# A change to a kernel

A Trainium2 kernel in raw Bass. Each change is traced through the code before it is run; then its result is given, and at the end why.

## The inputs

From the reference program:

~~~python
D_MODEL = 1024
BATCH = 1
SEQ = 256
DEPTH = 1
SSD_INNER = D_MODEL
SSD_HEAD_DIM = 64
SSD_HEADS = SSD_INNER // SSD_HEAD_DIM
SSD_GROUPS = 4
SSD_STATE = 128
SSD_CHUNK = 128
SSD_CONV = 4
SSD_BC = SSD_GROUPS * SSD_STATE
SSD_CONV_CH = SSD_INNER + 2 * SSD_BC
DT_MIN = 0.001
DT_MAX = 0.1
ATT_HEAD_DIM = 64
ATT_HEADS = D_MODEL // 128
ATT_INNER = ATT_HEADS * ATT_HEAD_DIM
Q_BLOCK = 128
N_GROUPS = 4
EXPERTS_PER_GROUP = 4
N_EXPERTS = N_GROUPS * EXPERTS_PER_GROUP
TOP_K = 2
EXPERT_FF = D_MODEL // 2
IN_SIZES = (SSD_INNER, SSD_CONV_CH, SSD_HEADS, ATT_INNER, ATT_INNER, ATT_INNER, ATT_HEADS, D_MODEL, D_MODEL)
N_IN = sum(IN_SIZES)
N_MOD = 6
DEEPNORM_ALPHA = (2 * DEPTH) ** 0.25
DEEPNORM_BETA = (8 * DEPTH) ** -0.25
LN_EPS = 1e-5
DEPTH_2 = 2
HEAD_DIM = 64
ROPE_THETA = 10000.0
NORM_EPS = 1e-6
QUERY_BLOCK = 128
N_MEM = 256
SWA_HEADS = 8
SWA_KV_HEADS = 2
SWA_WINDOW = 128
NSA_HEADS = 8
NSA_KV_GROUPS = 2
NSA_CMP_BLOCK = 32
NSA_CMP_STRIDE = 16
NSA_SEL_BLOCK = 64
def setup_inputs(seed=0):
    out = dict(first_inputs(seed))
    for name, value in second_inputs(seed + 1).items():
        if name != "x":
            out[name + "_2"] = value
    return out
def setup_inputs(seed=0):
    import zlib
    import numpy as np
    out = dict(_drawn_inputs(seed))
    spreads = {}
    factors = {'b_mod': 3.553,
     'conv_b': 5.441,
     'd_skip': 3.688,
     'ssd_norm_w': 4.55,
     'b_router_group': 6.046,
     'b_router_expert': 8.0,
     'swa_sinks_2': 3.651,
     'nsa_pe_k_2': 8.0,
     'mla_q_norm_2': 3.851,
     'norm_xattn_2': 3.464}
    for name, (base, spread) in spreads.items():
        noise = np.random.default_rng([zlib.crc32(name.encode()), seed]).standard_normal(out[name].shape)
        drawn = base * np.exp(spread * noise) if base else spread * noise
        out[name] = jnp.asarray(drawn.astype(out[name].dtype))
    for name, factor in factors.items():
        out[name] = (out[name] * factor).astype(out[name].dtype)
    return out
~~~

## The kernel

This version passes the check below. Parts that the changes do not touch are left out, as marked.

~~~python
from contextlib import ExitStack
import numpy as np
import concourse.bass as bass
from concourse import mybir
F32 = mybir.dt.float32
F32R = mybir.dt.float32r
I32 = mybir.dt.int32
ALU = mybir.AluOpType
ACT = mybir.ActivationFunctionType
AX_X = mybir.AxisListType.X
P = 128
SEQ = 256
TB = SEQ // P
D = 1024
KD = D // P
HALF = 512
LN_EPS = 1e-5
RMS_EPS = 1e-6
# ... lines 19 to 28 left out
FF = D // 2
KF = FF // P
# ... lines 31 to 35 left out
LAYERS = 2
HEADS, HD = 8, 64
# ... lines 38 to 40 left out
MLA_Q, MLA_KV, MLA_QK, MLA_ROPE = 384, 256, 96, 32
XH, XD = 4, 128
D_FF = 2816
KFF = D_FF // P
# ... lines 45 to 50 left out
SLOTS = 3
SLOT = KD * HALF
G_MIX, G_XATTN, G_MEM, G_FFN, G_QN, G_KVN, G_PEK, G_PEV, G_END = (
    int(v) for v in np.cumsum([0, KD, KD, KD, KD, MLA_Q // P, MLA_KV // P, 16, 16]))
class Bank:
    def __init__(self, ap, full, free, given=0):
        self.ap, self.full, self.free, self.given = ap, full, free, given
        self.start, self.per, self.uses, self.total = {}, {}, {}, given
    def begin(self, part, per_round):
        self.part, self.start[part], self.per[part], self.uses[part] = part, self.total, per_round, {}
    def turn(self, name, rnd=0):
# ... lines 62 to 69 left out
    def nth(self, part, name, rnd=0):
        return self.start[part] + rnd * self.per[part] + self.uses[part][rnd if part == "layer" else 0].index(name) + 1
class Steps:
    def __init__(self, eng, sem):
        self.eng, self.sem, self.base, self.n, self.rnd, self.per = eng, sem, 0, 0, 0, 0
    def begin(self, rnd, per):
        self.n, self.rnd, self.per = 0, rnd, per
    def done(self, ins):
        ins.then_inc(self.sem, 1)
        self.n += 1
    def settle(self):
        self.eng.wait_ge(self.sem, self.base + self.rnd * self.per + self.n)
# ... lines 82 to 84 left out
        self.n, self.rnd, self.per = 0, 0, 0
class Named:
    def __init__(self, sem, **parts):
        self.sem, self.parts, self.start, total = sem, {}, {}, 0
        for part, (rounds, names) in parts.items():
# ... lines 90 to 92 left out
    def at(self, part, name, rnd=0):
        names = self.parts[part]
        if isinstance(names, tuple):
            return self.start[part] + rnd * len(names[0]) + names[rnd].index(name) + 1
        return self.start[part] + rnd * len(names) + names.index(name) + 1
MOD_CHUNKS = [f"mod{i}" for i in range(6 * D // HALF)]
MOD_FIRST = [MOD_CHUNKS[i] for i in (2, 0, 3, 1)]
MOD_SUMMED = [8, 9, 10, 11, 4]
FIRST_CHUNKS = (MOD_FIRST + ["xbc0", "dtf"] + [f"xbc{i}" for i in range(1, 4)] + ["q", "k", "v", "z0", "z1", "ga0", "ga1", "mod8", "gs0", "mod9", "mod10", "att",
                "mod11", "gs1", "mod4", "mod5", "so0", "so1", "o0", "o1", "mod6", "mod7"])
# ... lines 103 to 109 stand in the diff
CMP_STEPS = [("cmp", 0, qb) for qb in range(TB)]
SEL_STEPS = [("sel", pp, qb) for pp in range(2) for qb in range(TB)]
WIN_STEPS = [("win", pp, qb) for pp in range(2) for qb in range(TB)]
MLA_STEPS = [("mla", pp, qb) for pp in range(2) for qb in range(TB)]
X_STEPS = [("x", pp, qb) for pp in range(2) for qb in range(TB)]
# ... lines 115 to 121 left out
    done = sum(GATE_PARTS_AT[:n])
    return GATE_PARTS[done:done + GATE_PARTS_AT[n]]
# ... lines 124 to 130 stand in the diff
SPLIT_X = [f"{tag}{i}" for tag, n in (("mix", 4), ("oa", 2), ("ob", 2), ("oc", 2), ("mem", 4), ("mg", 4), ("hx", 4), ("ox", 2), ("hf", 4)) for i in range(n)]
def chunk_size(name):
    if name.startswith("in"):
        return KD * (IN_AT[int(name[2:]) + 1] - IN_AT[int(name[2:])])
    return (KFF % KF) * D if name == "fd5" else SLOT
def step_tag(step):
    return f"{step[0]}{step[1]}{step[2]}"
# ... lines 138 to 150 left out
    place, at, landed = {}, 0, [0] * SLOTS
    for part, (rounds, names) in PARTS.items():
# ... lines 153 to 163 left out
PLACE = place_chunks()
def down_order(l):
# ... lines 166 to 172 stand in the diff
            return ctx.enter_context(nc.sbuf_tensor(name, shape, dt))
        def sem(name):
# ... lines 175 to 177 left out
        x_rows = sb("x_rows", [P, TB, D])
        h_rows_at = -(-nc.sbuf_base // 32) * 32
        h_rows = sb("h_rows", [P, TB, D])
        h_t_at = -(-nc.sbuf_base // 32) * 32
        h_t = sb("h_t", [P, KD, SEQ])
        ident = sb("ident", [P, P])
# ... lines 184 to 215 left out
        square_sum = sb("square_sum", [P, TB])
        var_in = sb("var_in", [P, TB])
        rstd = sb("rstd", [P, TB])
        g_col = sb("g_col", [P, G_END])
        mix_scale = sb("mix_scale", [P, 2, TB])
        ffn_scale = sb("ffn_scale", [P, TB])
# ... lines 222 to 237 left out
        first_low = nc.alloc_sbuf_tensor_at("first_low", [P, KD, SEQ], F32R, offset=h_rows_at)
        h_t_r = nc.alloc_sbuf_tensor_at("h_t_r", [P, KD, SEQ], F32R, offset=h_t_at)
        def view(at, *shape):
            n = int(np.prod(shape))
            assert at + n <= ARENA, (at, shape)
            v = arena[:, at:at + n]
            if len(shape) == 2:
                v = v.rearrange("p (a b) -> p a b", b=shape[1])
            elif len(shape) == 3:
                v = v.rearrange("p (a b c) -> p a b c", b=shape[1], c=shape[2])
            return v
        GATES_AT = 12 * D + CONV_TILES * (SEQ + CONV_K - 1) + TB * D
        at = 0
# ... lines 251 to 293 left out
        scores = view(at, 2, 4, SEQ)
# ... lines 295 to 299 left out
        PW = C_G
        at = 0
# ... lines 302 to 310 left out
        mem_v = rot[:, 0, 0:1024].rearrange("p (t n) -> p t n", t=TB)
        x_gain = rot[:, 0, 0:D]
        at += 2816
        qt = view(at, 8, SEQ)
        merged = view(at, TB, D)
        at += 2048
        kt = view(at, 8, SEQ)
# ... lines 318 to 321 left out
        o_a, o_b, o_c = (view(at + 1024 * i, TB, HALF) for i in range(3))
# ... lines 323 to 326 left out
        lat = view(at, TB, MLA_Q + MLA_KV)
# ... lines 328 to 340 left out
        at = S_AT + 3072
        o_tmp = view(at, 4, HD)
        at += 256
        mla_v = rot[:, 0, 0:1024].rearrange("p (t n) -> p t n", t=TB)
# ... lines 345 to 347 left out
        QT_AT, LAT_AT = TB * PW + TB * 3 * D + 2816, TB * PW + TB * 3 * D + 2816 + 8192
# ... lines 349 to 355 left out
        for rnd in range(LAYERS):
# ... lines 357 to 367 left out
        ROT_AT, KT_AT = QT_AT - 2816, QT_AT + 2048
        o_low = {"a": view_r("oa_low", LAT_AT - 1024, KF, SEQ), "b": view_r("ob_low", SLOT, KF, SEQ), "c": view_r("oc_low", ROT_AT, KF, SEQ)}
# ... lines 370 to 375 stand in the diff
            ap = ctx.enter_context(nc.psum_tensor(f"ps_{name}", [P, n * HALF], F32))
            return Bank(ap, sem(f"{name}_full"), sem(f"{name}_free"))
        G0, G1 = bank("g0", 0, 1), bank("g1", 1, 1)
# ... lines 379 to 385 stand in the diff
                return G[i - 9]
# ... lines 387 to 396 left out
            return v.rearrange("p (k q s) -> p k q s", s=2, q=P)
# ... lines 398 to 404 stand in the diff
        landed = [sem(f"landed{s}") for s in range(SLOTS)]
# ... lines 406 to 417 left out
        high_ready = Named(sem("high_ready"), first=(1, ["xbc0a"] + FIRST_SPLIT), layer=(LAYERS, SPLITS))
        low_ready = Named(sem("low_ready"), first=(1, ["xbc0a"] + FIRST_SPLIT), layer=(LAYERS, SPLITS))
        x_high = Named(sem("x_high"), layer=(LAYERS, SPLIT_X))
# ... lines 421 to 429 left out
        x_ready = Named(sem("x_ready"), mid=(1, ["x0", "x1"]), layer=(LAYERS, ["ffn0", "ffn1"]))
# ... lines 431 to 433 left out
        squares = Named(sem("squares"), first=(1, ["gy0", "gy1"]), layer=(LAYERS, norms), last=(1, ["out0", "out1"]))
        var_ready = Named(sem("var_ready"), first=(1, ["h", "gy0", "gy1", "ln1_0", "h2_0", "ln1_1", "h2_1"]), mid=(1, ["ln2"]), layer=(LAYERS, norms), last=(1, ["out0", "out1"]))
# ... lines 436 to 442 stand in the diff
        mod_parts = sem("mod_parts")
# ... lines 444 to 447 left out
        used = {}
        def chunk(eng, part, name, rnd=0):
# ... lines 450 to 462 left out
        def _(pe):
            def claim(b, name, rnd=0):
                v = b.turn(name, rnd)
                if not (isinstance(v, int) and v == 0):
                    pe.wait_ge(b.free, v)
# ... lines 468 to 474 left out
            def turned(part, tag, n, rnd=0, first=None):
                for r in range(max(0, n - 2) if first is None else first, n):
                    b = (X, O)[r % 2]
                    pe.wait_ge(b.free, b.nth(part, f"{tag}{r}", rnd))
            def turn_rows(tag, pieces, rnd=0, size=P, ready={}, first=0):
                for r in range(2 * first, len(pieces), 2):
                    if r // 2 in ready:
                        pe.wait_ge(*ready[r // 2])
                    b = (X, O)[r // 2 % 2]
                    claim(b, f"{tag}{r // 2}", rnd)
                    for i, piece in enumerate(pieces[r:r + 2]):
                        for tb in range(TB):
                            ins = pe.transpose(b.ap[0:size, i * SEQ + tb * P:i * SEQ + (tb + 1) * P], piece(tb), ident[:, :])
                    ins.then_inc(b.full, 1)
# ... lines 489 to 492 left out
            def split_chunk(name, k, n, rnd, part="layer"):
                pe.wait_ge(low_ready.sem, low_ready.at(part, *in_round(name, rnd)))
                return keys(high_of(name, rnd), k, n), keys(ring_r[:, PLACE[part, name][0], :], k, n)
            def passes(lhs, rhs):
                return [(lhs[0], rhs[0]), (lhs[0], rhs[1]), (lhs[1], rhs[0])] if isinstance(lhs, tuple) else [(lhs, rhs)]
            def product_rows(part, name, tag, lhs, w, nk, lo, n, rnd=0, last=True, blocks=range(TB), midway=None):
                for tb in blocks:
                    b = banks_of(part, tag)[tb]
                    claim(b, tag, rnd)
                    both = passes(lhs, w)
                    for k in range(nk):
                        if midway is not None and tb == blocks[0] and k == nk // 2:
                            midway()
                        for i, (x, a) in enumerate(both):
                            ins = pe.matmul(b.ap[:, 0:n], x[:, k, tb * P:(tb + 1) * P], a[:, k, lo:lo + n],
                                            start=k == 0 and i == 0, stop=k == nk - 1 and i == len(both) - 1)
                    ins.then_inc(b.full, 1)
                if last:
                    used[part, name] = (b, tag)
            def product_turned(part, name, tag, rhs, w, nk, rnd=0, midway=None, second_half=None):
                for f in range(4):
# ... lines 514 to 518 left out
                    for k in range(nk):
                        if midway is not None and f == 0 and k == nk // 2:
                            midway()
                        both = passes(w, rhs)
# ... lines 523 to 532 left out
            def score_step(part, step, q, kk, rnd=0):
                kind, pp, qb = step
                nk = keys_of(step)
                claim(S, step_tag(step), rnd)
                s4 = S.ap[:, :].rearrange("p (i n) -> p i n", n=SEQ)
                for i in range(heads_of(step)):
                    half, pr = divmod(i, 2)
                    if kind in ("mla", "x"):
                        head, lo, n = heads_of(step) * pp + i, 0, MLA_QK if kind == "mla" else XD
                        ins = pe.matmul(s4[:, i, 0:nk], q[0:n, head, qb * P:(qb + 1) * P], kk[0:n, head, 0:nk], start=True, stop=True)
                        continue
                    lo, pair = HD * half, 2 * pp + pr
# ... lines 545 to 553 left out
            def turn_probs(part, step, rnd=0):
                tag, kbs = step_tag(step), keys_of(step) // P
                p4 = PT.ap[:, :].rearrange("p (i b n) -> p i b n", i=4, b=2)
                pe.wait_ge(probs.sem, probs.at(part, tag, rnd))
                claim(PT, tag, rnd)
# ... lines 559 to 565 stand in the diff
                claim(O, tag, rnd)
                pe.wait_ge(PT.free, PT.nth(part, tag, rnd))
                for i in range(heads_of(step)):
                    for b in range(kbs):
                        ins = pe.matmul(O.ap[:, i * width:(i + 1) * width], probs_t[:, i, b, :], v(step, i, b),
                                        start=b == 0, stop=b == kbs - 1)
                ins.then_inc(O.full, 1)
            def attention(part, steps, q, kk, v, rnd=0, width=HD, filler=None, inner={}):
                for step in steps[:2]:
                    score_step(part, step, q, kk(step), rnd)
                for n, step in enumerate(steps):
                    if filler and step in FILLERS:
                        filler(FILLERS[step])
                    turn_probs(part, step, rnd)
                    if n + 2 < len(steps):
                        score_step(part, steps[n + 2], q, kk(steps[n + 2]), rnd)
                    if n in inner:
                        modulation(inner[n])
                    output_step(part, step, v, rnd, width)
# ... lines 585 to 654 left out
                pe.wait_ge(rows.sem, rows.at("first", ("h_left", "h_right")[half]))
# ... lines 656 to 681 left out
                pe.wait_ge(low_ready.sem, low_ready.at("first", "xbc0"))
            x = first_high, first_low
            pe.wait_ge(first_low_ready, 1)
            pe.wait_ge(low_ready.sem, low_ready.at("first", "xbc0a"))
# ... lines 686 to 765 left out
                pe.wait_ge(rows.sem, rows.at("first", f"gy{tb}"))
                turn_block("gy", tb, lambda k: ssd_y[:, tb, k * P:(k + 1) * P])
            def mg_block(tb):
                pe.wait_ge(rows.sem, rows.at("first", f"mg{tb}"))
# ... lines 770 to 792 left out
                pe.wait_ge(rows.sem, rows.at("first", f"h2_{tb}"))
# ... lines 794 to 896 left out
                    pe.wait_ge(x_ready.sem, x_ready.at("layer", f"ffn{r // 2}", l - 1))
# ... lines 898 to 904 left out
            for l in range(LAYERS):
# ... lines 906 to 932 left out
                pe.wait_ge(low_ready.sem, low_ready.at("layer", "g0a", l))
                w = keys(high_of("g0", l), KD, HALF), keys(ring_r[:, PLACE["layer", "g0"][0], :], KD, HALF)
                product_rows("layer", "g0", "g0", (mix_high, mix_low), w, KD, 0, HALF, l,
                             midway=lambda: pe.wait_ge(low_ready.sem, low_ready.at("layer", "g0", l)))
                pe.wait_ge(rows.sem, rows.at("layer", "lat", l))
# ... lines 938 to 948 left out
                pe.wait_ge(rows.sem, rows.at("layer", "twice", l))
                turn_rows("nsc", [pair(kc_twice, 0, i) for i in range(4)], l)
                pe.wait_ge(rows.sem, rows.at("layer", "swa", l))
# ... lines 952 to 987 left out
                    pe.wait_ge(probs.sem, probs.at("layer", step_tag(step), l))
# ... lines 989 to 1003 left out
                pe.wait_ge(rows.sem, rows.at("layer", "nsa", l))
# ... lines 1005 to 1008 left out
                for n in range(len(MIXER_STEPS)):
# ... lines 1010 to 1016 left out
                        pe.wait_ge(rows.sem, rows.at("layer", "mla_v", l))
# ... lines 1018 to 1025 left out
                        pe.wait_ge(rows.sem, rows.at("layer", "blk", l))
# ... lines 1027 to 1032 left out
                    if n == AT_CMPKV:
                        pe.wait_ge(rows.sem, rows.at("layer", "hcv", l))
# ... lines 1035 to 1042 left out
                for name, src in (("a", o_a), ("b", o_b), ("c", o_c)):
                    if name == "b":
                        pe.wait_ge(rows.sem, rows.at("layer", "ob", l))
                    else:
                        pe.wait_ge(O.free, O.nth("layer", step_tag((SWA_STEPS if name == "a" else MLA_STEPS)[-1]), l))
                    turn_rows(f"o{name}", [lambda tb, k=k, s=src: s[:, tb, k * P:(k + 1) * P] for k in range(KF)], l)
                def mem_half(r):
                    turn_rows("mem", [lambda tb, k=k: mem_rows[:, tb, k * P:(k + 1) * P] for k in range(4 * r + 4)], l, first=2 * r)
# ... lines 1051 to 1057 stand in the diff
                pe.wait_ge(rows.sem, rows.at("layer", "mem", l))
                mem_half(0)
                turned("layer", "oc", 2, l)
                w = split_chunk("brc", KF, D, l)
# ... lines 1062 to 1065 left out
                def merged_ready():
                    pe.wait_ge(rows.sem, rows.at("layer", "merged", l))
                    merged_half(0)
                product_turned("layer", "memk", "memk", (mem_high, mem_low), split_chunk("memk", KD, HALF, l), KD, l, second_half=merged_ready)
                merged_half(1)
# ... lines 1071 to 1097 stand in the diff
                def gate_up(f, lo, hi):
                    b = G[f // 2]
                    for k in range(lo, hi):
                        for i, (a, x) in enumerate(passes(w, (hf_high, h_low))):
# ... lines 1102 to 1112 left out
                gate_up(1, 0, KD).then_inc(G0.full, 1)
                gate_up(2, KD // 2, KD)
                pe.wait_ge(rstd_ready.sem, rstd_ready.at("layer", "ffn", l))
# ... lines 1116 to 1300 left out
                pool.wait_ge(var_ready.sem, var_ready.at("first", name))
# ... lines 1302 to 1307 left out
                pool.wait_ge(var_ready.sem, var_ready.at("last", f"out{tb}"))
                pool.tensor_tensor(rstd[:, tb:tb + 1], var_in[:, tb:tb + 1], half_power[:, tb:tb + 1], ALU.pow).then_inc(rstd_ready.sem, 1)
        @block.scalar
        def _(act):
# ... lines 1312 to 1330 left out
            def take(part, name, dst, func=ACT.Copy, scale=1.0, rnd=0, only=range(2)):
                for i in only:
                    b = banks_of(part, name)[i]
                    d = dst(i)
                    act.wait_ge(b.full, b.nth(part, name, rnd))
                    src = b.ap[:, 0:d.free_size()]
                    if len(d.shape) == 3:
                        src = src.rearrange("p (a n) -> p a n", n=d.shape[2])
                    elif len(d.shape) == 4:
                        src = src.rearrange("p (a b n) -> p a b n", b=d.shape[2], n=d.shape[3])
                    act.activation(d, src, func, scale=scale if isinstance(scale, float) else scale[:, i:i + 1]).then_inc(b.free, 1)
            def square_rows(part, name, src, junk, rnd=0):
                act.activation(junk(0), src(0), ACT.Square, accum_out=square_sum[:, 0:1])
                act.activation(junk(1), src(1), ACT.Square, accum_out=square_sum[:, 1:2]).then_inc(squares.sem, 1)
            def make_high(name, rnd, *free, part="layer"):
                slot, count, per = PLACE[part, name]
                act.wait_ge(landed[slot], count + rnd * per)
                for where, value in free:
                    act.wait_ge(where, value)
                n = chunk_size(name)
                act.activation(high_of(name, rnd)[:, 0:n], ring[:, slot, 0:n], ACT.Copy).then_inc(high_ready.sem, 1)
            def turned_high(tag, tiles, dst, rnd, gains=None, start=0):
                for k in range(start, tiles):
                    b, i = (X, O)[k // 2 % 2], k % 2
                    if i == 0:
                        act.wait_ge(b.full, b.nth("layer", f"{tag}{k // 2}", rnd))
                    if gains is not None:
                        ins = act.activation(dst[:, k, :], b.ap[:, i * SEQ:(i + 1) * SEQ], ACT.Copy, scale=gains[:, k:k + 1])
                    elif i == 1:
                        ins = act.activation(dst[:, k - 1:k + 1, :], b.ap[:, :].rearrange("p (k n) -> p k n", n=SEQ), ACT.Copy)
                    if i == 1:
                        ins.then_inc(x_high.sem, 1)
            def exp_step(part, step, rnd=0):
                tag, nk = step_tag(step), keys_of(step)
                n = masked.parts[part].index(tag)
                act.wait_ge(masked.sem, masked.at(part, tag, rnd))
# ... lines 1367 to 1377 stand in the diff
                    if filler and step in FILLERS:
                        filler(FILLERS[step])
                    kb, nh = keys_of(step) // P, heads_of(step)
                    act.wait_ge(PT.full, PT.nth(part, step_tag(step), rnd))
                    act.activation(probs_t[:, 0:nh, 0:kb, :], PT.ap[:, :].rearrange("p (i b n) -> p i b n", i=4, b=2)[:, 0:nh, 0:kb, :], ACT.Copy)\
                        .then_inc(PT.free, 1)
                    if n in between:
                        between[n]()
# ... lines 1386 to 1504 left out
            for l in range(LAYERS):
                def done(tag):
                    b = banks_of("layer", tag)[1]
                    return b.full, b.nth("layer", tag, l)
# ... lines 1509 to 1517 left out
                    act.wait_ge(x_ready.sem, x_ready.at("layer", "ffn1", l - 1))
# ... lines 1519 to 1522 left out
                act.wait_ge(rstd_ready.sem, rstd_ready.at("layer", "mix", l))
# ... lines 1524 to 1545 left out
                act.wait_ge(var_ready.sem, var_ready.at("layer", "qn", l))
# ... lines 1547 to 1573 left out
                act.wait_ge(rows.sem, rows.at("layer", "swa", l))
# ... lines 1575 to 1589 left out
                    act.wait_ge(masked.sem, masked.at("layer", step_tag(step), l))
                    act.activation(scores[:, n % 2, 0, 0:P], scores[:, n % 2, 0, 0:P], ACT.Exp, scale=-1.0).then_inc(probs.sem, 1)
                mixer_exp(0)
                for n, step in enumerate(MIXER_STEPS):
# ... lines 1594 to 1615 left out
                    if n == FIRST_MLA:
                        act.wait_ge(rows.sem, rows.at("layer", "mla_v", l))
                        make_high("bra", l)
                act.wait_ge(O.full, O.nth("layer", step_tag(MLA_STEPS[-1]), l))
# ... lines 1620 to 1627 left out
                make_high("memk", l, done("brb1"))
                turned_high("mem", KD, mem_high, l, g_col[:, G_MEM:], KD // 2)
                make_high("out0", l, done("brc1"))
                for half in range(2):
# ... lines 1632 to 1652 stand in the diff
                    act.wait_ge(b.free, b.nth("layer", "xo1", l))
                if l + 1 == LAYERS:
                    act.dma_start(x_gain[:, :], t["norm_final_2"].rearrange("(a n) -> a n", a=1).broadcast_to([P, D])).then_inc(in_ln, 16)
                square_rows("layer", "ffn", lambda tb: x_rows[:, tb, :], lambda tb: h_rows[:, tb, :], l)
                act.wait_ge(X.full, X.nth("layer", "root", l))
                act.activation(root_row[:, 0, :], X.ap[:, 0:SEQ], ACT.Copy).then_inc(X.free, 1)
                def hidden_high(c):
                    act.wait_ge(G1.free, G1.nth("layer", f"gu{c}", l))
                    act.activation(ff_high[:, 2 * c:2 * c + 2, :], ff_t[:, 2 * c:2 * c + 2, :], ACT.Copy).then_inc(ff_high_ready, 1)
                for c in range(KFF // 2):
                    act.wait_ge(G0.free, G0.nth("layer", f"gu{c}", l))
                    act.activation(ff_tmp[:, c % 2, :], ff_tmp[:, 4 + c % 2, :], ACT.Tanh, scale=0.5).then_inc(gate_tanhed, 1)
# ... lines 1665 to 1676 left out
                act.wait_ge(x_ready.sem, x_ready.at("layer", f"ffn{tb}", LAYERS - 1))
                act.activation(h_rows[:, tb, :], x_rows[:, tb, :], ACT.Square, accum_out=square_sum[:, tb:tb + 1]).then_inc(squares.sem, 1)
        @block.vector
        def _(dve):
# ... lines 1681 to 1691 left out
            def turned_low(tag, tiles, dst, high, rnd, gains=None, start=0):
                for k in range(start, tiles):
                    b, i = (X, O)[k // 2 % 2], k % 2
                    if i == 0:
                        dve.wait_ge(x_high.sem, x_high.at("layer", f"{tag}{k // 2}", rnd))
                    if gains is not None:
                        ins = dve.scalar_tensor_tensor(dst[:, k, :], b.ap[:, i * SEQ:(i + 1) * SEQ], gains[:, k:k + 1],
                                                       high[:, k, :].bitcast(F32), ALU.mult, ALU.subtract)
                    elif i == 1:
                        ins = dve.tensor_tensor(dst[:, k - 1:k + 1, :], b.ap[:, :].rearrange("p (k n) -> p k n", n=SEQ),
                                                high[:, k - 1:k + 1, :].bitcast(F32), ALU.subtract)
                    if i == 1:
                        ins.then_inc(b.free, 1)
            def make_low(name, part="layer", rnd=0):
                n, slot = chunk_size(name), PLACE[part, name][0]
                dve.wait_ge(high_ready.sem, high_ready.at(part, *in_round(name, rnd)))
                dve.tensor_tensor(ring_r[:, slot, 0:n], ring[:, slot, 0:n], high_of(name, rnd)[:, 0:n].bitcast(F32), ALU.subtract).then_inc(low_ready.sem, 1)
            def rms_rows(part, name, n, eps, src, dst, rnd=0):
                dve.wait_ge(squares.sem, squares.at(part, name, rnd))
                dve.tensor_scalar(var_in[:, :], square_sum[:, :], 1.0 / n, eps, ALU.mult, ALU.add).then_inc(var_ready.sem, 1)
                dve.wait_ge(rstd_ready.sem, rstd_ready.at(part, name, rnd))
                for tb in range(TB):
                    ins = dve.tensor_scalar(dst(tb), src(tb), rstd[:, tb:tb + 1], None, ALU.mult)
                return ins
            def layer_norm(part, name, src, dst):
# ... lines 1717 to 1723 left out
                dve.tensor_scalar(var_in[:, :], mean_var[:, :, 1], LN_EPS, None, ALU.add).then_inc(var_ready.sem, 1)
            def layer_norm_end(part, name, src, dst):
                dve.wait_ge(rstd_ready.sem, rstd_ready.at(part, name))
# ... lines 1727 to 1733 left out
            def mask_step(part, step, rnd=0):
                kind, pp, qb = step
                tag, nk = step_tag(step), keys_of(step)
                n = masked.parts[part].index(tag)
# ... lines 1738 to 1748 stand in the diff
                ins.then_inc(S.free, 1)
                dve.wait_ge(S.free, S.nth(part, tag, rnd))
                ins = dve.tensor_reduce(low, dst, AX_X, ALU.min)
                if kind == "swa":
# ... lines 1753 to 1760 left out
            def finish_step(part, step, dst, rnd=0, gate=None, width=HD, first=False):
                tag = step_tag(step)
                n = masked.parts[part].index(tag)
                nh = heads_of(step)
# ... lines 1765 to 1788 left out
            def attention(part, steps, dst, rnd=0, gate=None, width=HD, end=None, between={}):
# ... lines 1790 to 1856 left out
                dve.wait_ge(rows.sem, rows.at("first", name))
# ... lines 1858 to 1866 left out
                dve.wait_ge(high_ready.sem, high_ready.at("first", name))
# ... lines 1868 to 2028 left out
                dve.wait_ge(squares.sem, squares.at("first", f"gy{tb}"))
                dve.tensor_scalar(var_in[:, one_tb], square_sum[:, one_tb], 1.0 / D, LN_EPS, ALU.mult, ALU.add).then_inc(var_ready.sem, 1)
                dve.wait_ge(rstd_ready.sem, rstd_ready.at("first", f"gy{tb}"))
# ... lines 2032 to 2092 left out
                dve.wait_ge(rstd_ready.sem, rstd_ready.at("first", f"ln1_{tb}"))
# ... lines 2094 to 2102 left out
                dve.wait_ge(rstd_ready.sem, rstd_ready.at("first", f"h2_{tb}"))
# ... lines 2104 to 2280 left out
            for l in range(LAYERS):
                if l:
                    mix_low_half(l, 1)
                dve.wait_ge(squares.sem, squares.at("layer", "mix", l))
                dve.tensor_scalar(var_in[:, :], square_sum[:, :], 1.0 / D, RMS_EPS, ALU.mult, ALU.add).then_inc(var_ready.sem, 1)
                dve.wait_ge(rstd_ready.sem, rstd_ready.at("layer", "mix", l))
# ... lines 2287 to 2319 left out
                dve.wait_ge(rows.sem, rows.at("layer", "swa", l))
# ... lines 2321 to 2329 left out
                    dve.wait_ge(high_ready.sem, high_ready.at("layer", name, l))
                    dve.tensor_tensor(ring_r[:, slot, part], ring[:, slot, part], high_of("g0", l)[:, part].bitcast(F32), ALU.subtract).then_inc(low_ready.sem, 1)
                st.done(rms_rows("layer", "qn", MLA_Q, RMS_EPS, lambda tb: proj[:, tb, C_QA:C_KV], lambda tb: lat[:, tb, 0:MLA_Q], l))
                rms_rows("layer", "kvn", MLA_KV, RMS_EPS, lambda tb: proj[:, tb, C_KV:C_KR], lambda tb: lat[:, tb, MLA_Q:], l).then_inc(rows.sem, 1)
# ... lines 2334 to 2340 left out
                dve.wait_ge(rows.sem, rows.at("layer", "nsa", l))
# ... lines 2342 to 2398 left out
                    dve.wait_ge(probs.sem, probs.at("layer", step_tag(step), l))
# ... lines 2400 to 2471 left out
                for j, name in enumerate("abc"):
# ... lines 2473 to 2485 left out
                    if j == 0:
                        make_low("brc", rnd=l)
                        rms_rows("layer", "mem", D, RMS_EPS, lambda tb: mem_rows[:, tb, :], lambda tb: mem_rows[:, tb, :], l).then_inc(rows.sem, 1)
# ... lines 2489 to 2492 left out
                ins.then_inc(rows.sem, 1)
                make_low("out0", rnd=l)
                turned_low("mg", KD, h_low, mg_high, l)
                make_low("out1", rnd=l)
                for i in range(2):
                    for tb, b in enumerate(banks_of("layer", f"out{i}")):
                        x = x_rows[:, tb, i * HALF:(i + 1) * HALF]
# ... lines 2500 to 2513 stand in the diff
                        x = x_rows[:, tb, half * HALF:(half + 1) * HALF]
                        dve.wait_ge(b.full, b.nth("layer", f"xo{half}", l))
# ... lines 2516 to 2519 left out
                dve.wait_ge(squares.sem, squares.at("layer", "ffn", l))
                dve.tensor_scalar(var_in[:, :], square_sum[:, :], 1.0 / D, RMS_EPS, ALU.mult, ALU.add).then_inc(var_ready.sem, 1)
                dve.wait_ge(rstd_ready.sem, rstd_ready.at("layer", "ffn", l))
                st.done(dve.tensor_scalar(ffn_scale[:, :], rstd[:, :], 0.5, None, ALU.mult))
                make_low("gu1", rnd=l)
                def hidden_low(c):
                    v = ff_t[:, 2 * c:2 * c + 2, :]
                    dve.wait_ge(ff_high_ready, l * (KFF // 2) + c + 1)
                    dve.tensor_tensor(ff_low[:, 2 * c:2 * c + 2, :], v, ff_high[:, 2 * c:2 * c + 2, :].bitcast(F32), ALU.subtract).then_inc(ff_low_ready, 1)
                for c in range(KFF // 2):
                    if c == 0:
                        dve.wait_ge(X.free, X.nth("layer", "root", l))
                    dve.wait_ge(G0.full, G0.nth("layer", f"gu{c}", l))
                    dve.tensor_tensor(ff_tmp[:, 4 + c % 2, :].rearrange("p (k n) -> p k n", n=SEQ), G0.ap[:, :].rearrange("p (k n) -> p k n", n=SEQ),
                                      across(root_row[:, 0, :], 2), ALU.mult).then_inc(G0.free, 1)
# ... lines 2535 to 2570 left out
                dve.wait_ge(squares.sem, squares.at("last", f"out{tb}"))
                dve.tensor_scalar(var_in[:, tb:tb + 1], square_sum[:, tb:tb + 1], 1.0 / D, RMS_EPS, ALU.mult, ALU.add).then_inc(var_ready.sem, 1)
            def out_rows(tb):
                dve.wait_ge(rstd_ready.sem, rstd_ready.at("last", f"out{tb}"))
# ... lines 2575 to 2612 left out
~~~

## The check

Each version is built for the chip and then run in the instruction-level simulator with its race detector on. The run must end, and the outputs must be finite and agree with the reference within bounds. A version can fail by a data race, a semaphore race, a deadlock, NaN or inf, wrong values, a read of memory that it has not written, or a refusal by the build. The simulator fills memory that was never written with NaN and refuses most reads of bytes that still belong to an earlier tile. The race detector takes semaphore waits and drains, with what follows from them, as order. Queue order serves between TensorE's matmuls and transposes, except in the row-tile case below; on another engine it does not order a compute instruction's write after an earlier compute instruction's read, whatever the distance. It also counts as data races, when nothing orders them, two engines on one PSUM bank and 32-partition quadrant, reads included; two matmuls from different row tiles of one tiling mode into one bank and quadrant; and two Pool instructions in which different Q7 cores both read or both write the same 16 partitions, the cores being counted from each operand's start partition. A wait on an engine's compute instruction covers its earlier compute instructions. Most reads of SBUF or PSUM bytes last written under another tensor's name are refused, padding included.

## Change 1, to the kernel above

~~~diff
--- before.py
+++ after.py
@@ -103,7 +103,7 @@
 PAIR_CHUNKS = ["gate0", "gate1", "up0", "up1", "down0", "down1"]
 GATE_CHUNKS = [f"g{i}" for i in range(6)]
 LAYER_CHUNKS = ([f"in{i}" for i in IN_ORDERS[0]] + ["g0", "qb", "kvb", "g1", "g2", "cmp", "g3", "g4", "g5"]
-                + ["bra", "brb", "brc", "memk", "out0", "out1", "memv", "xq", "xo"]
+                + ["bra", "brb", "brc", "memk", "out0", "out1", "xq", "memv", "xo"]
                 + [f"gu{i}" for i in range(KFF // 2)] + [f"fd{i}" for i in range(6)])
 FOX_STEPS = [("fox", pp, qb) for pp in range(2) for qb in range(TB)]
 SWA_STEPS = [("swa", pp, qb) for pp in range(2) for qb in range(TB)]
@@ -124,7 +124,7 @@
 AT_CMPH, AT_CMPKV, AT_BLK = 2, 4, 0
 FIRST_CMP, FIRST_MLA = MIXER_STEPS.index(CMP_STEPS[0]), MIXER_STEPS.index(MLA_STEPS[0])
 FIRST_SPLIT = [f"xbc{i}" for i in range(4)] + ["q", "k", "v", "z0", "z1", "ga0", "ga1"]
-SPLIT = ["bra", "brb", "brc", "memk", "out0", "out1", "memv", "xq", "xo"] + [f"gu{i}" for i in range(KFF // 2)] + [f"fd{i}" for i in range(6)]
+SPLIT = ["bra", "brb", "brc", "memk", "out0", "out1", "xq", "memv", "xo"] + [f"gu{i}" for i in range(KFF // 2)] + [f"fd{i}" for i in range(6)]
 SPLITS = ([f"in{i}" for i in IN_ORDERS[0]] + ["g0a", "g0"] + SPLIT[:-1] + ["next in0", "fd5"], [f"in{i}" for i in IN_ORDERS[1][1:]] + ["g0a", "g0"] + SPLIT)
 def in_round(name, rnd):
     return ("next in0", rnd - 1) if name == "in0" and rnd else (name, rnd)
@@ -166,7 +166,7 @@
     if l + 1 < LAYERS:
         return [(half, tb) for half in range(2) for tb in range(TB)]
     return [(half, tb) for tb in range(TB) for half in range(2)]
-LAYER_USES = {"G0": 33, "G1": 33, "S": 30, "P": 30, "O": 45, "X": 30}
+LAYER_USES = {"G0": 34, "G1": 33, "S": 29, "P": 30, "O": 45, "X": 30}
 def two_blocks(nc, t, out):
     with ExitStack() as ctx, nc.allow_non_contiguous_dma(reason="small vectors turned onto partitions"):
         def sb(name, shape, dt=F32):
@@ -370,6 +370,7 @@
         o_high = {"a": view_r("oa_high", ROT_AT + 1024, KF, SEQ), "b": view_r("ob_high", KT_AT, KF, SEQ), "c": view_r("oc_high", KT_AT + 1024, KF, SEQ)}
         o_low["x"], o_high["x"] = o_low["a"], o_high["a"]
         mg_high, mem_high, hf_high = (view_r(name, v, KD, SEQ) for name, v in (("mg_high", ROT_AT), ("mem_high", KT_AT + 3072), ("hf_high", QT_AT)))
+        hx_low, x_scores = first_low, h_rows[:, :, :].rearrange("p t (i n) -> p t i n", n=SEQ)
         hx_high, mem_low, h_low = view_r("hx_high", 2 * PW, KD, SEQ), view_r("mem_low", S_AT, KD, SEQ), h_t_r
         ff_high, ff_low = view_r("ff_high", KT_AT, KFF, SEQ), view_r("ff_low", TB * PW, KFF, SEQ)
         def bank(name, first, n):
@@ -379,7 +380,7 @@
         S, PT = bank("s", 2, 2), bank("p", 4, 2)
         O, X = bank("o", 6, 1), bank("x", 7, 1)
         G, BANKS = (G0, G1), {"G0": G0, "G1": G1, "S": S, "P": PT, "O": O, "X": X}
-        ASIDE = ("in1", "bra1", "brb1", "brc1", "out1", "memv", "xo1")
+        ASIDE = ("in1", "bra1", "brb1", "brc1", "out1", "xo1")
         dt_lanes, group_sel = mod[:, 4, 0:SEQ], mod[:, 5, 0:24]
         def mod_bank(i):
             if i in (9, 10):
@@ -398,7 +399,11 @@
         def mod_cols(i):
             return mod[:, i // 2, i % 2 * HALF:(i % 2 + 1) * HALF]
         def banks_of(part, tag):
+            if part == "layer" and tag == "memv":
+                return PT, G0
             return (S, PT) if part == "layer" and tag in ASIDE else G
+        def scores_of(step, n):
+            return (x_scores if step[0] == "x" else scores)[:, n % 2]
         M0, M1, MO, MX = (Bank(b.ap, sem(f"expert_{n}_full"), sem(f"expert_{n}_free"), given)
                           for n, b, given in (("g0", G0, 2), ("g1", G1, 2), ("o", O, 1), ("x", X, 1)))
         EXPERT_BANKS = (M0, M1, MO, MX)
@@ -436,7 +441,7 @@
         rstd_ready = Named(sem("rstd_ready"), first=(1, ["h", "gy0", "gy1", "ln1_0", "h2_0", "ln1_1", "h2_1"]), mid=(1, ["ln2"]), layer=(LAYERS, norms), last=(1, ["out0", "out1"]))
         gy_ready = sem("gy_ready")
         rows = Named(sem("rows_ready"), first=(1, ["h_left", "h_right", "gy0", "gy1", "mg0", "mg1", "h2_0", "h2_1"]),
-                     layer=(LAYERS, ["swa", "nsa", "twice", "lat", "mk", "blk", "hcv", "mla_v", "ob", "mem", "merged", "xattn"]))
+                     layer=(LAYERS, ["swa", "nsa", "twice", "lat", "mk", "blk", "hcv", "mla_v", "ob", "mem", "merged"]))
         masked = Named(sem("scores_masked"), first=(1, [step_tag(s) for s in FOX_STEPS]), layer=(LAYERS, [step_tag(s) for s in LAYER_STEPS]))
         probs = Named(sem("probs_ready"), first=(1, [step_tag(s) for s in FOX_STEPS]), layer=(LAYERS, [step_tag(s) for s in LAYER_STEPS]))
         in_layer, in_mem = sem("in_layer"), sem("in_mem")
@@ -559,7 +564,7 @@
                 n = masked.parts[part].index(tag)
                 for i in range(heads_of(step)):
                     for b in range(kbs):
-                        ins = pe.transpose(p4[:, i, b, :], scores[:, n % 2, i, b * P:(b + 1) * P], ident[:, :])
+                        ins = pe.transpose(p4[:, i, b, :], scores_of(step, n)[:, i, b * P:(b + 1) * P], ident[:, :])
                 ins.then_inc(PT.full, 1)
             def output_step(part, step, v, rnd=0, width=HD):
                 tag, kbs = step_tag(step), keys_of(step) // P
@@ -1051,7 +1056,9 @@
                 def merged_half(r):
                     turn_rows("mg", [lambda tb, k=k: merged[:, tb, k * P:(k + 1) * P] for k in range(4 * r + 4)], l, first=2 * r)
                 def query_half(r):
-                    turn_rows("hx", [lambda tb, k=k: h_rows[:, tb, k * P:(k + 1) * P] for k in range(4 * r + 4)], l, first=2 * r)
+                    for b in banks_of("layer", f"out{r}"):
+                        pe.wait_ge(b.free, b.nth("layer", f"out{r}", l))
+                    turn_rows("hx", [lambda tb, k=k: x_rows[:, tb, k * P:(k + 1) * P] for k in range(4 * r + 4)], l, first=2 * r)
                 for name in "ab":
                     turned("layer", f"o{name}", 2, l)
                     product_wide("layer", f"br{name}", (o_high[name], o_low[name]), l)
@@ -1071,27 +1078,77 @@
                 turned("layer", "mg", 2, l, 0)
                 product_rows("layer", "out0", "out0", (mg_high, h_low), split_chunk("out0", KD, HALF, l), KD, 0, HALF, l,
                              midway=lambda: turned("layer", "mg", 4, l))
-                product_rows("layer", "out1", "out1", (mg_high, h_low), split_chunk("out1", KD, HALF, l), KD, 0, HALF, l)
+                w = split_chunk("out1", KD, HALF, l)
+                product_rows("layer", "out1", "out1", (mg_high, h_low), w, KD, 0, HALF, l, last=False, blocks=[0])
+                query_half(0)
+                product_rows("layer", "out1", "out1", (mg_high, h_low), w, KD, 0, HALF, l, blocks=[1])
+                w_q = split_chunk("xq", KD, HALF, l)
+                def queries(f, lo, hi):
+                    for k in range(lo, hi):
+                        for i, (a, x) in enumerate(passes(w_q, (hx_high, hx_low))):
+                            ins = pe.matmul(G[f // 2].ap[:, (f % 2) * SEQ:(f % 2 + 1) * SEQ], a[:, k, f * P:(f + 1) * P], x[:, k, :],
+                                            start=k == 0 and i == 0, stop=k == KD - 1 and i == 2)
+                    return ins
+                def x_output(n):
+                    output_step("layer", X_STEPS[n], lambda s, i, b: mem_v[:, b, (2 * s[1] + i) * XD:(2 * s[1] + i + 1) * XD], l, XD)
+                turned("layer", "hx", 2, l, 0)
+                claim(G0, "xq", l)
+                queries(0, 0, KD // 2)
+                query_half(1)
+                claim(G1, "xq", l)
+                queries(2, 0, KD // 2)
+                turned("layer", "hx", 4, l)
+                queries(0, KD // 2, KD)
+                queries(1, 0, KD).then_inc(G0.full, 1)
+                queries(2, KD // 2, KD)
+                pe.wait_ge(G0.free, G0.nth("layer", "xq", l))
+                score_step("layer", X_STEPS[0], qt, kt, l)
+                queries(3, 0, KD).then_inc(G1.full, 1)
+                used["layer", "xq"] = (G1, "xq")
                 w = split_chunk("memv", KD, HALF, l)
                 product_rows("layer", "memv", "memv", (mem_high, mem_low), w, KD, 0, HALF, l, last=False, blocks=[0])
-                pe.wait_ge(rows.sem, rows.at("layer", "xattn", l))
-                query_half(0)
-                product_rows("layer", "memv", "memv", (mem_high, mem_low), w, KD, 0, HALF, l, blocks=[1], midway=lambda: query_half(1))
-                turned("layer", "hx", 2, l, 0)
-                product_turned("layer", "xq", "xq", (hx_high, h_low), split_chunk("xq", KD, HALF, l), KD, l, midway=lambda: turned("layer", "hx", 4, l))
-                for b in G:
-                    pe.wait_ge(b.free, b.nth("layer", "xq", l))
-                attention("layer", X_STEPS, qt, lambda s: kt, lambda s, i, b: mem_v[:, b, (2 * s[1] + i) * XD:(2 * s[1] + i + 1) * XD], l, XD)
+                score_step("layer", X_STEPS[1], qt, kt, l)
+                turn_probs("layer", X_STEPS[0], l)
+                product_rows("layer", "memv", "memv", (mem_high, mem_low), w, KD, 0, HALF, l, blocks=[1])
+                pe.wait_ge(G1.free, G1.nth("layer", "xq", l))
+                score_step("layer", X_STEPS[2], qt, kt, l)
+                pe.wait_ge(G0.free, G0.nth("layer", "memv", l))
+                x_output(0)
+                turn_probs("layer", X_STEPS[1], l)
+                score_step("layer", X_STEPS[3], qt, kt, l)
+                x_output(1)
+                turn_probs("layer", X_STEPS[2], l)
+                pe.wait_ge(O.free, O.nth("layer", step_tag(X_STEPS[1]), l))
+                o_turned = [lambda tb, k=k: o_a[:, tb, k * P:(k + 1) * P] for k in range(KF)]
+                turn_rows("ox", o_turned[:2], l)
+                x_output(2)
+                turn_probs("layer", X_STEPS[3], l)
+                w, both = split_chunk("xo", KF, D, l), (o_high["x"], o_low["x"])
+                def from_heads(half, tb, lo, hi):
+                    b = banks_of("layer", f"xo{half}")[tb]
+                    if lo == 0:
+                        claim(b, f"xo{half}", l)
+                    for k in range(lo, hi):
+                        for i, (x, a) in enumerate(passes(both, w)):
+                            ins = pe.matmul(b.ap[:, 0:HALF], x[:, k, tb * P:(tb + 1) * P], a[:, k, half * HALF:(half + 1) * HALF],
+                                            start=k == 0 and i == 0, stop=k == KF - 1 and i == 2)
+                    if hi == KF:
+                        ins.then_inc(b.full, 1)
+                pe.wait_ge(X.free, X.nth("layer", "ox0", l))
+                from_heads(0, 0, 0, KF // 2)
+                x_output(3)
+                from_heads(0, 1, 0, KF // 2)
                 pe.wait_ge(O.free, O.nth("layer", step_tag(X_STEPS[-1]), l))
-                turn_rows("ox", [lambda tb, k=k: o_a[:, tb, k * P:(k + 1) * P] for k in range(KF)], l)
+                turn_rows("ox", o_turned, l, first=1)
+                from_heads(1, 0, 0, KF // 2)
                 turned("layer", "ox", 2, l)
+                from_heads(0, 0, KF // 2, KF)
+                from_heads(0, 1, KF // 2, KF)
+                from_heads(1, 0, KF // 2, KF)
                 def ffn_rows(half):
                     for b in banks_of("layer", f"xo{half}"):
                         pe.wait_ge(b.free, b.nth("layer", f"xo{half}", l))
                     turn_rows("hf", [lambda tb, k=k: x_rows[:, tb, k * P:(k + 1) * P] for k in range(4 * half + 4)], l, first=2 * half)
-                w, both = split_chunk("xo", KF, D, l), (o_high["x"], o_low["x"])
-                product_rows("layer", "xo", "xo0", both, w, KF, 0, HALF, l, last=False)
-                product_rows("layer", "xo", "xo1", both, w, KF, HALF, HALF, l, last=False, blocks=[0])
                 ffn_rows(0)
                 product_rows("layer", "xo", "xo1", both, w, KF, HALF, HALF, l, blocks=[1])
                 w = split_chunk("gu0", KD, HALF, l)
@@ -1367,11 +1424,13 @@
                 if step[0] == "swa":
                     act.activation(sink_e[:, n % 4, 4:8], sink_e[:, n % 4, 0:4], ACT.Exp)
                 for i in range(heads_of(step)):
-                    s = scores[:, n % 2, i, 0:nk]
+                    s = scores_of(step, n)[:, i, 0:nk]
                     ins = act.activation(s, s, ACT.Exp, bias=neg_max[:, n % 2, i:i + 1], scale=-1.0, accum_out=den[:, n % 4, i:i + 1])
                 ins.then_inc(probs.sem, 1)
             def attention(part, steps, rnd=0, filler=None, between={}):
                 exp_step(part, steps[0], rnd)
+                if -1 in between:
+                    between[-1]()
                 for n, step in enumerate(steps):
                     if n + 1 < len(steps):
                         exp_step(part, steps[n + 1], rnd)
@@ -1632,21 +1691,22 @@
                     take("layer", "memk", lambda j: kt[:, 2 * j:2 * j + 2, :], rnd=l, only=[half])
                     turned_high("mg", (half + 1) * KD // 2, mg_high, l, start=half * KD // 2)
                 make_high("out1", l, done("memk"))
-                make_high("memv", l, done("out0"))
+                make_high("xq", l, done("out0"))
+                turned_high("hx", KD, hx_high, l, g_col[:, G_XATTN:])
+                make_high("memv", l, done("out1"))
                 for b in banks_of("layer", "out1"):
                     act.wait_ge(b.free, b.nth("layer", "out1", l))
-                square_rows("layer", "xattn", lambda tb: x_rows[:, tb, :], lambda tb: h_rows[:, tb, :], l)
-                make_high("xq", l, done("out1"))
-                take("layer", "memv", lambda tb: mem_v[:, tb, :], rnd=l, only=[0])
-                turned_high("hx", KD, hx_high, l, g_col[:, G_XATTN:])
-                take("layer", "memv", lambda tb: mem_v[:, tb, :], rnd=l, only=[1])
-                make_high("xo", l, done("memv"))
+                square_rows("layer", "xattn", lambda tb: x_rows[:, tb, :], lambda tb: merged[:, tb, :], l)
                 if l + 1 < LAYERS:
                     layer_vectors(l + 1)
+                act.wait_ge(squares.sem, squares.at("layer", "xattn", l))
                 take("layer", "xq", lambda j: qt[:, 2 * j:2 * j + 2, :], rnd=l)
-                attention("layer", X_STEPS, l)
-                turned_high("ox", KF, o_high["x"], l)
-                make_high("gu0", l, done("xq"))
+                make_high("xo", l, done("xq"))
+                def take_values(tb):
+                    take("layer", "memv", lambda tb: mem_v[:, tb, :], rnd=l, only=[tb])
+                attention("layer", X_STEPS, l, between={-1: lambda: take_values(0), 0: lambda: take_values(1), 2: lambda: turned_high("ox", KF // 2, o_high["x"], l)})
+                turned_high("ox", KF, o_high["x"], l, start=KF // 2)
+                make_high("gu0", l, done("memv"))
                 make_high("gu1", l)
                 turned_high("hf", KD, hf_high, l, g_col[:, G_FFN:])
                 for b in banks_of("layer", "xo1"):
@@ -1738,11 +1798,11 @@
                 scale = {"mla": MLA_QK, "x": XD}.get(kind, HD) ** -0.5
                 nh = heads_of(step)
                 s4 = S.ap[:, :].rearrange("p (i n) -> p i n", n=SEQ)[:, 0:nh, 0:nk]
-                dst = scores[:, n % 2, 0:nh, 0:nk]
+                dst = scores_of(step, n)[:, 0:nh, 0:nk]
                 low = neg_max[:, n % 2, 0:nh]
                 dve.wait_ge(S.full, S.nth(part, tag, rnd))
                 if kind == "x":
-                    ins = dve.tensor_scalar(dst, s4, -scale, None, ALU.mult)
+                    ins = dve.tensor_scalar(dst, s4, ffn_scale[:, qb:qb + 1], None, ALU.mult)
                 else:
                     m = causal[:, P:SEQ] if qb == 0 else windowed[:, :] if kind == "swa" else causal[:, :]
                     ins = dve.scalar_tensor_tensor(dst, s4, -scale, across(m, 4), ALU.mult, ALU.add)
@@ -2500,14 +2560,18 @@
                         dve.wait_ge(b.full, b.nth("layer", f"out{i}", l))
                         dve.scalar_tensor_tensor(x, b.ap[:, 0:HALF], 0.5, x, ALU.mult, ALU.add).then_inc(b.free, 1)
                     if i == 0:
-                        make_low("memv", rnd=l)
-                rms_rows("layer", "xattn", D, RMS_EPS, lambda tb: x_rows[:, tb, :], lambda tb: h_rows[:, tb, :], l).then_inc(rows.sem, 1)
-                turned_low("hx", KD // 2, h_low, hx_high, l, g_col[:, G_XATTN:])
-                make_low("xq", rnd=l)
-                turned_low("hx", KD, h_low, hx_high, l, g_col[:, G_XATTN:], start=KD // 2)
-                make_low("xo", rnd=l)
-                attention("layer", X_STEPS, lambda s: o_a[:, s[2], s[1] * 2 * XD:(s[1] + 1) * 2 * XD].rearrange("p (i d) -> p i d", d=XD), l, None, XD)
-                turned_low("ox", KF, o_low["x"], o_high["x"], l)
+                        make_low("xq", rnd=l)
+                        turned_low("hx", KD // 2, hx_low, hx_high, l, g_col[:, G_XATTN:])
+                turned_low("hx", KD, hx_low, hx_high, l, g_col[:, G_XATTN:], start=KD // 2)
+                make_low("memv", rnd=l)
+                dve.wait_ge(squares.sem, squares.at("layer", "xattn", l))
+                dve.tensor_scalar(var_in[:, :], square_sum[:, :], 1.0 / D, RMS_EPS, ALU.mult, ALU.add).then_inc(var_ready.sem, 1)
+                dve.wait_ge(rstd_ready.sem, rstd_ready.at("layer", "xattn", l))
+                st.done(dve.tensor_scalar(ffn_scale[:, :], rstd[:, :], -XD ** -0.5, None, ALU.mult))
+                st.settle()
+                attention("layer", X_STEPS, lambda s: o_a[:, s[2], s[1] * 2 * XD:(s[1] + 1) * 2 * XD].rearrange("p (i d) -> p i d", d=XD), l, None, XD,
+                          between={-2: lambda: make_low("xo", rnd=l), 1: lambda: turned_low("ox", KF // 2, o_low["x"], o_high["x"], l)})
+                turned_low("ox", KF, o_low["x"], o_high["x"], l, start=KF // 2)
                 make_low("gu0", rnd=l)
                 for half in range(2):
                     for tb, b in enumerate(banks_of("layer", f"xo{half}")):
~~~

### Trace

**Step 1, the hunks.**
- LAYER_CHUNKS and SPLIT put "xq" before "memv".
- LAYER_USES: G0 goes 33 to 34, S goes 30 to 29.
- New `hx_low = first_low` and `x_scores`, a [P, 2, 4, 256] view of `h_rows`.
- `banks_of("layer","memv")` moves from (S, PT) to (PT, G0). `scores_of` selects the scores buffer.
- `rows` loses "xattn".
- turn_probs reads through `scores_of`.
- `query_half` transposes `x_rows` behind the out{r} frees.
- PE: hx, xq, scores, memv, outputs, ox and xo are interleaved by hand.
- ACT: exp_step uses `scores_of`; `between[-1]` is added; xq, hx, memv, squares (junk in `merged`), xo and values are reordered.
- DVE: x scores are scaled by `ffn_scale`; xq, hx and memv lows are reordered; the norm becomes a scale; `between` has keys -2 and 1.

**Step 2, bank counts.** Do the constants hold? memv block 0 stays one PT use, and block 1 leaves S (block 0's old bank was S, block 1's was PT) for G0. The pair is now PT and G0 instead of S and PT: S 30-1=29, G0 33+1=34, PT 30. xq still claims G0 and G1 once each; hx0..3 alternate X, O, X, O; ox0 is X and ox1 is O. The counts agree.

**Step 3, named counters.** ACT makes highs in the order out1, xq, memv, xo, gu0. DVE makes lows out1, xq, memv, xo, gu0. SPLIT has that order. SPLIT_X has mg, hx, ox, hf, and ACT turns them so. Named.at resolves correctly. The removed `rows` "xattn" loses both its wait and its increment.

**Step 4, high copies.** Each high waits for the chunk two before: xq on `done("out0")`, memv on `done("out1")`, xo on `done("xq")`, gu0 on `done("memv")`. `done` takes bank [1]: G1 for xq, signalled by `queries(3, 0, KD).then_inc(G1.full, 1)`, the last xq product; G0 for memv, signalled by block 1. The body of `high_of` is left out, but the alternation of the waits is kept.

**Step 5, hx inputs.** Half 0 reads columns 0:512 of `x_rows` after both out0 frees, half 1 columns 512:1024 after both out1 frees. DVE increments those frees with the `x` update itself. DVE lowers hx0 and hx1 before updating from out1, and these need only half 0, so no cycle arises. `turned("layer","hx",2,l,0)` and later `turned(...,4)` cover `hx_low` for k 0..3 and 4..7. Closed.

**Step 6, arithmetic.** The gain stays in the turned copy; the row factor rstd moves to the score. `ffn_scale[:, qb:qb + 1]` is per query row, and -XD**-0.5 times rstd matches the old -scale on normalised rows. The settle precedes its use as a scalar operand. The PSUM input is single and the scalar is [P,1] in SBUF: legal. Values hold.

**Step 7, overlay of `hx_low` and `x_scores`.** `first_low` is allocated at `h_rows_at` with 8*256 = 2048 floats, exactly the 2*1024 floats of `h_rows`. `x_scores[:, 0]` is floats 0..1023, which is k 0..3 of `hx_low`; `x_scores[:, 1]` is k 4..7. A two-head step writes 512 floats, covering k 0,1 or k 4,5. So the question is whether every `hx_low` read ends before the first mask write.

PE order is:
`queries(1, 0, KD).then_inc(G0.full, 1)`
`queries(2, KD // 2, KD)`
`pe.wait_ge(G0.free, ...)`
`score_step("layer", X_STEPS[0], qt, kt, l)`
`queries(3, 0, KD).then_inc(G1.full, 1)`

`passes(w_q, (hx_high, hx_low))` has (high w, hx_low) as its second pass, so queries(3) reads `hx_low` at k = 0..7. That comes after the matmul that raises S.full for x00.

DVE in mask_step does `dve.wait_ge(S.full, S.nth(part, tag, rnd))`, then `dve.tensor_scalar(dst, s4, ffn_scale..., ALU.mult)` with `dst` in `x_scores`. S.full for x00 covers earlier PE work only, hence queries 0, 1 and 2, not 3.

**Step 8, can something else order it?** Before attention, DVE waits squares "xattn" and rstd "xattn". ACT squares precede `take("layer","xq")`, so neither waits for queries(3). The only link is `make_low("xo")`: it waits high_ready xo, which ACT signals after `make_high("xo", l, done("xq"))`, hence after G1.full. That closes the hazard only if it runs before the first mask.

It is passed as `between={-2: ...}`. DVE attention's body is left out. The printed signs are these: in ACT attention, the new key -1 runs after `exp_step(part, steps[0], rnd)`, the iteration whose look-ahead n+1 is step 0. With PE running two score steps ahead, DVE's look-ahead is n+2, so key -2 corresponds to the point after mask 0. A call meant to run before everything would need no `between` entry, standing as a plain line as `make_low("memv")` does. Under that reading mask 0 writes while queries(3) is unfinished, with no path between them. If the entry ran first, the hazard would vanish.

**Step 9, later masks.** Mask 1 follows the xo low in either reading, and by then G1.full of xq has been passed. Masks 2 and 3 reuse the halves after the S.full of a score that follows the transposes turn_probs 0 and 1 on PE. Only mask 0 is exposed.

**Step 10, memv and values.** `mem_low` sits at `S_AT`, so block 1 of memv runs beside x scores; these now live in `h_rows`, which keeps them apart. ACT `take_values(0)` follows exp 0 and waits PT.full memv; PE turn_probs 0 claims PT after it. PE waits G0.free memv before x_output(0), covering both halves of `mem_v`. score X_STEPS[2] uses heads 2,3 and waits G1.free. `kt` was taken by ACT before xq, so G0.free covers it. Closed.

**Step 11, ACT junk.** `merged` shares its place with `qt`. The squares come after mg3 was full, and `act.wait_ge(squares.sem, ...)` precedes the `qt` writes. Closed.

**Step 12, ox and deadlock.** PE's turn of ox0 waits O.free x01, after turn_probs 2. ACT's key 2 needs exp 3, hence mask 3, and score 3 comes before x_output(1) on PE. DVE's key 1 waits for ACT's ox0 high; with a look-ahead of two, mask 3 precedes it and no cycle forms. With a look-ahead of one it would stall. The two-step look-ahead that avoids this is the same one that puts key -2 after mask 0. `o_high["x"]` at ROT_AT+1024 lies past `mem_v`'s 1024 floats and over the dead `mg_high`. The xo partial products use G0, G1 and S, each its own group and bank, with ox0's X.free waited before k 0,1 and ox1 before k 2,3.

**Step 13, weighing.** The forecast is a data race in layer 0: DVE's first x mask writes `h_rows` bytes that PE's queries(3) still reads as `first_low`, S.full of x00 being raised ahead of it. It rests on the place of key -2, inferred and not printed, so some chance of passing remains. Wrong data or a read under another name would follow from the same overlap, but the missing order is met first.

Verdict before the run: it fails with a data race (chance of passing: 30 in 100).

### Result

The version failed with a data race.

~~~text
RaceCondition: Single-core race (core 0)
WRITE(h_rows) without proper synchronization with prior op READ(first_low_50) which is PE instruction #3430, but this WRITE is only synchronized with PE instructions through #3428.
Prior Instruction I-3558 :  PE Matmult out=[dt.float32@ps_g1_set+256:[[512, 128], [1, 256]]] in=[dt.float32r@first_low_50_set:[[2048, 128], [1, 256]], dt.float32r@late_w1_55_set+384:[[4096, 128], [1, 128]]] start_tensor_calc=False stop_tensor_calc=False tile_size=(128, 128) tile_position=(0, 0) 
Current Instruction I-11854 : DVE TensorScalarPtr wait:S[s_full]>=36 out=[dt.float32@h_rows_set:[[2048, 128], [1, 512]]] in=[dt.float32@ps_s_set:[[1024, 128], [1, 512]], dt.float32@ffn_scale_set:[[2, 128], [1, 1]]] op0=AluOpType.mult reverse0=False op1=AluOpType.bypass reverse1=False apply_transpose=False is_tensor_scalar_addr=False is_scalar_tensor_tensor=False is_tensor_tensor_scan=False negate_second_output=False  update:S[s_free]++1
~~~

## Trying a fix

Steps 7 and 8 found it. PE #3430 is the second pass of `queries(3, 0, KD)` at k = 0: output `ps_g1`+256, weights +384, moving `first_low`. DVE's first x mask waits `s_full`>=36, which reaches only #3428, the last matmul of the x00 scores.

~~~diff
--- before.py
+++ after.py
@@ -1102,7 +1102,7 @@
                 queries(1, 0, KD).then_inc(G0.full, 1)
                 queries(2, KD // 2, KD)
+                queries(3, 0, KD).then_inc(G1.full, 1)
                 pe.wait_ge(G0.free, G0.nth("layer", "xq", l))
                 score_step("layer", X_STEPS[0], qt, kt, l)
-                queries(3, 0, KD).then_inc(G1.full, 1)
                 used["layer", "xq"] = (G1, "xq")
                 w = split_chunk("memv", KD, HALF, l)
~~~

The wait on S.full for x00 now covers all four query products, so every `hx_low` read ends before mask 0 writes `x_scores`. `queries(3)` needs only G1, already claimed, and both lows of hx, already awaited, so no cycle or count changes. What remains is what the first race may have hidden: left-out attention bodies, `layer_vectors`, and the arena places of `hx_high`, `o_a` and `mem_low`. The printed orders of those uses look closed. Chance of passing: 77 in 100.

The patched version passed the check.

The patched version passed, so the run bears out the PE order as the fault; it was not run on a chip. The patch cures it, giving up x00's scores ahead of the last query product; the rest of the interleaving stays. A DVE wait on G1.full of "xq" before its x attention is another place. "`queries(3)` needs only G1 ... and both lows of hx" is too narrow: it also reads `w_q` and `hx_high`, both already awaited.

## Why change 1 failed

The rule comes from the check and the message: a wait covers PE work only up to the signalled instruction. What PE issues after the signal is unordered against the waiting engine unless another wait orders it, even when it was meant to fill time.

Before the change `product_turned` issued all the xq products, and PE waited for the frees of both G banks before any x score. The scores also had their own place, apart from the low half of hx.

A chip is exposed too: the Trainium skill's overview page calls unsynchronised access to one memory by independent engines a real hazard. Whether values come out wrong there would depend on timing, and this was not tried.

The trace in hindsight. The forecast was right. Step 7 decided it by setting S.full of x00 ahead of queries(3) on the bytes of `hx_low`.

Step 2 is false in "memv block 0 stays one PT use, and block 1 leaves S": block 0 moves from S to PT and block 1 from PT to G0. The totals 34, 29 and 30 still hold.

Step 8 inferred the place of key -2 from the left-out DVE loop; the result settles that it had not run before mask 0. Step 9's "Mask 1 follows the xo low in either reading" is also a guess. Printed order suffices there, since score 1 follows queries(3) on PE, in the failing and in the patched version. Step 12's look-ahead and step 4's `high_of` rest on left-out lines; the patched version's pass showed no fault there.

To carry over. When a score buffer is laid over an operand of a matmul group and a score step is hoisted into that group, check that the first write of the shared bytes is ordered after the group's last read of them. The score's own semaphore gives that order if it is raised after the last read. A wait on another semaphore that covers that read serves too, if it stands before the first write.
